# Decoder block with two gated attention branches and a convolutional gated feed-forward

A Trainium2 kernel in Tile, and a series of changes to it. Each change is traced through the code, then its result is given.

The kernel streams weight chunks from HBM through `raw` tiles (the first two head chunks through `gates`) and splits each into a float32r high part and remainder, so every large projection is three matmuls summed in PSUM. All matmul outputs come from eight `bank` slots; TensorE runs in written order under `manual_schedule`, while ScalarE and VectorE normalise, apply rotary factors, run the softmax and evacuate the banks, and GpSimd adds squares and does part of the forget chain. Keys are stored in `kT` as 64-token blocks 3, 2, 0, 1, and the second query tile is scored with its halves swapped, so `mask3`, `bias`, `V[:, 1]` and the `flip` in `values` follow that order. Two branches, one of them with a forget-gate bias, are gated, projected and added to the residual, and a gated feed-forward with a three-tap convolution ends the block. Data dependencies on tiles, the release of slots and a few explicit `after` edges order the engines.

## The inputs

The reference program's inputs, by name, type and shape:

~~~text
x: float32 [1, 256, 1024]
attn_norm_g: float32 [1, 1024]
w_in: float32 [1, 1024, 5128]
b_forget: float32 [1, 8]
b_gate: float32 [1, 2, 1024]
moba_q_norm_g: float32 [1, 64]
moba_k_norm_g: float32 [1, 64]
fox_q_norm_g: float32 [1, 64]
fox_k_norm_g: float32 [1, 64]
w_branch_moba: float32 [1, 512, 1024]
w_branch_fox: float32 [1, 512, 1024]
w_out: float32 [1, 1024, 1024]
ffn_norm_g: float32 [1, 1024]
w_ffn_up: float32 [1, 1024, 5632]
ffn_conv_w: float32 [1, 3, 2816]
ffn_conv_b: float32 [1, 2816]
w_ffn_down: float32 [1, 2816, 1024]
~~~

## The kernel

This version passes the check below.

~~~python
from contextlib import ExitStack
import numpy as np
import concourse.bass as bass
import concourse.tile as tile
from concourse import mybir
from concourse._compat import with_exitstack
F32 = mybir.dt.float32
F32R = mybir.dt.float32r
BF16 = mybir.dt.bfloat16
AF = mybir.ActivationFunctionType
ALU = mybir.AluOpType
AX = mybir.AxisListType
PSUM = bass.MemoryType.PSUM
DRAM = bass.MemoryType.DRAM
P = 128
S = 256
NT = 2
D = 1024
KT = D // P
HD = 64
NH = 8
W4 = 512
DFF = 2816
NF = DFF // P
EPS = 1e-6
BIG = 1e30
HALF = 8
RB, HB, AHEAD = 3, 6, 5
NWARM = 9
SOON = 45
GAPS = (160, 96)
QUARTERS = ((0, 1), (3, 2))
HX = S + 8
HEADW = HX + 2 * W4
C_G2, C_BG, C_CW, C_CB, C_QG, C_BF, C_GR = 0, 8, 24, 90, 112, 116, 124
C_END = 156
@with_exitstack
def decoder_block(ctx, tc, a, out):
    nc = tc.nc
    sb = ctx.enter_context(tc.tile_pool(name="sb", bufs=1))
    ps = ctx.enter_context(tc.tile_pool(name="ps", bufs=1, space=PSUM))
    dr = ctx.enter_context(tc.tile_pool(name="dr", bufs=1, space=DRAM))
    ctx.enter_context(tc.manual_schedule(engines={mybir.EngineType.PE}))
    def T(shape, tag, bufs=1, dt=F32):
        return sb.tile(shape, dt, tag=tag, bufs=bufs, name=tag)
    def flip(a):
        return a.rearrange("p (h c) -> p h c", h=2)[:, ::-1]
    def bank():
        return ps.tile([P, 512], F32, tag="bank", bufs=8, name="bank")
    def gap(tag, n):
        nc.gpsimd.memset(T([P, n // 4], tag), 0.0)
    def T16(n, tag, dt=F32R):
        t = T([P, n * S + 64], tag, 1, dt)
        return t[:, 4:4 + n * S].rearrange("p (k t) -> p k t", k=n)
    gap("gap0", GAPS[0])
    for tag in ("whi", "wlo"):
        T([P, 1088], tag, HB, F32R)
    gap("gap1", GAPS[1])
    for tag in ("xh", "xl", "oh", "ol"):
        T16(KT, tag)
    for tag in ("qT", "kT", "aT"):
        T16(4, tag)
    nc.scalar.preload_act_table_set("natural_log_exp_and_others")
    chunks = [("qkv", m, h) for m in range(4) for h in range(2)]
    chunks += [("wg", c) for c in range(KT)]
    chunks += [("wb", c) for c in range(4)]
    chunks += [("wo", c) for c in range(4)]
    for j in range(NF // 2):
        chunks += [("wu", 2 * j), ("wu", 2 * j + 1)]
        if j > 0:
            chunks.append(("wd", j - 1))
    chunks.append(("wd", NF // 2 - 1))
    units = [(("head", k), 0) for k in range(KT)] + [(c, h) for c in chunks for h in range(2)]
    pos = {u: i for i, u in enumerate(units)}
    split = {}
    loads = {}
    rs_done = []
    state = {"next": 0, "raw": None}
    def after(i, j):
        tc.add_manual_dep(i.ins, j.ins.name, mybir.DependencyInfo(mybir.DependencyClass.NoSync, mybir.DependencyReason.DATA), reason="order")
    def load(upto):
        while state["next"] <= min(upto, len(units) - 1):
            c, h = units[state["next"]]
            if c[0] == "head":
                k = c[1]
                if k < 2:
                    raw = gates[:, 4 * k:4 * k + 4].rearrange("p a b t -> p (a b t)")
                    for s0, s1 in ((0, HX + W4), (HX + W4, HEADW)):
                        loads[c] = nc.sync.dma_start(raw[:, s0:s1], a["head"][k][:, s0:s1])
                    x, g, raw = raw[:, 0:S], raw[:, S:S + 1], raw[:, HX:HEADW]
                    nc.gpsimd.tensor_copy(xT[:, k], x)
                else:
                    if k % 2 == 0:
                        state["raw"] = T([P, 2048], "raw", RB)
                    raw = state["raw"][:, k % 2 * 1024:(k % 2 + 1) * 1024]
                    x, g = xT[:, k], g1[:, k:k + 1]
                    nc.sync.dma_start(x, a["head"][k][:, 0:S])
                    loads[c] = nc.sync.dma_start(raw, a["head"][k][:, HX:HEADW])
                xlo = split_x(k, x, g)
                at, n = 44, 2 if k < 2 else 1
            else:
                at, n = 44 if c[0] == "qkv" else 0, 1
                if h == 0:
                    src = a[c[0]]
                    for j in c[1:]:
                        src = src[j]
                    state["raw"] = T([P, 2048], "raw", RB)
                    loads[c] = nc.sync.dma_start(state["raw"], src)
                raw = state["raw"][:, h * 1024:(h + 1) * 1024]
            hi = T([P, 1088], "whi", HB, F32R)[:, at:at + 1024]
            lo = T([P, 1088], "wlo", HB, F32R)[:, at:at + 1024]
            w = 1024 // n
            for j in range(n):
                s = slice(j * w, (j + 1) * w)
                i = nc.scalar.activation(hi[:, s], raw[:, s], AF.Copy)
                d = nc.vector.tensor_tensor(lo[:, s], raw[:, s], hi[:, s].bitcast(F32), op=ALU.subtract)
                if (c, h) == (("qkv", 0, 1), 0):
                    after(i, rs_done[0])
                    after(d, rs_done[1])
                if c[0] == "head" and j == 0:
                    after(d, xlo)
            if c[0] == "head":
                square_x(k, x, i)
            split[c, h] = (hi, lo)
            state["next"] += 1
    def use(c, h):
        load(min(pos[c, h] + AHEAD, KT + 1) if c[0] == "head" else pos[c, h] + AHEAD)
        return split.pop((c, h))
    gates = T([P, KT, 2, S], "gates")
    sm = T([P, C_END], "sm")
    g1 = T([P, KT], "g1")
    nc.scalar.dma_start(g1, a["g1"])
    def col(c, n=1):
        return sm[:, c:c + n]
    xT = T([P, KT, S], "xT")
    xh = T16(KT, "xh")
    xl = T16(KT, "xl")
    xss = T([P, 2, S], "xss")
    xsq = []
    def split_x(k, x, g):
        if k < 2:
            nc.vector.tensor_scalar_mul(xh[:, k], x, g)
        else:
            nc.scalar.activation(xh[:, k], x, AF.Copy, scale=g)
        return nc.vector.scalar_tensor_tensor(xl[:, k], x, g, xh[:, k].bitcast(F32), op0=ALU.mult, op1=ALU.subtract)
    def square_x(k, x, i):
        sq = T([P, 512], "sq", 2)[:, 0:S]
        after(nc.scalar.activation(sq, x, AF.Square), i)
        if k == 1:
            nc.gpsimd.tensor_tensor(xss[:, 1], xsq[0], sq, op=ALU.add)
        elif k > 1:
            nc.gpsimd.tensor_tensor(xss[:, k % 2], xss[:, (k + 1) % 2], sq, op=ALU.add)
        xsq.append(sq)
    warm = nc.const_aps.tensor(1.0, (P, 512), BF16)
    wp = bank()
    for j in range(NWARM):
        nc.tensor.matmul(wp, warm[:, 0:P], warm, start=True, stop=True)
    load(5)
    ones1 = T([P, 1], "ones1")
    nc.vector.memset(ones1, 1.0)
    cst = T([P, 840], "cst")
    ident = cst[:, 0:128]
    tri = cst[:, 128:256]
    ones = cst[:, 256:384]
    mask3 = cst[:, 384:768]
    cos2 = cst[:, 768:832].rearrange("p (t c) -> p t c", t=NT)
    sel = cst[:, 832:840]
    wfr = T([P, KT, NH], "wfr")
    wfg = T([P, KT, 32], "wfg")
    nc.gpsimd.memset(wfg, 0.0)
    gq = T([P, 2], "gq")
    def tables():
        for t, n in ((sm, "smalls"), (cst, "consts"), (wfr, "wf")):
            after(nc.sync.dma_start(t, a[n]), loads["head", KT - 1])
        nc.vector.tensor_scalar_mul(gq, sm[:, C_QG:C_QG + 4:2], -HD ** -0.5)
        nc.vector.tensor_tensor(wfg[:, :, 0:NH], wfr, g1[:, :, None].to_broadcast([P, KT, NH]), op=ALU.mult)
    def rsqrt_mean(dst, ss, n, shape, tag, bufs=2):
        w = T([P, 3] + shape, tag, bufs)
        v, y, t = w[:, 0], w[:, 1], w[:, 2]
        nc.vector.tensor_scalar(v, ss, 1.0 / n, EPS, op0=ALU.mult, op1=ALU.add)
        i = nc.scalar.activation(t, v, AF.Ln), nc.scalar.activation(y, t, AF.Exp, scale=-0.5)
        nc.vector.scalar_tensor_tensor(t, v, -0.5, y, op0=ALU.mult, op1=ALU.mult)
        nc.vector.tensor_tensor(t, t, y, op=ALU.mult)
        d = nc.vector.scalar_tensor_tensor(dst, t, 1.5, y, op0=ALU.add, op1=ALU.mult)
        return i + (d,)
    rs = T([P, NT], "rs")
    rope = []
    def norm1():
        ssp = bank()
        for t in range(NT):
            nc.tensor.matmul(ssp[:, t:t + 1], xss[:, 1, t * P:(t + 1) * P], ones1, start=True, stop=True)
        rs_done.extend(rsqrt_mean(rs, ssp[:, 0:NT], D, [NT], "rsv")[1:])
        for i in range(2):
            gr = sm[:, C_GR + 16 * i:C_GR + 16 * (i + 1)][:, None, :].to_broadcast([P, NT, 16])
            rc = T([P, NT, 16], f"rc{i}")
            rsn = T([P, NT, 16], f"rsn{i}")
            nc.vector.tensor_tensor(rc, cos2[:, :, 0:16], gr, op=ALU.mult)
            nc.vector.tensor_tensor(rsn, cos2[:, :, 16:32], gr, op=ALU.mult)
            rope.append((rc, rsn))
    V = T([P, NT, 2 * W4], "V")
    def project_qk(k, pts):
        wh, wl = use(("head", k), 0)
        for m, pt in enumerate(pts):
            rh, rl = wh[:, m * W4:(m + 1) * W4], wl[:, m * W4:(m + 1) * W4]
            for i, (lhs, rhs) in enumerate(((xh, rh), (xl, rh), (xh, rl))):
                for t in range(NT):
                    nc.tensor.matmul(pt[t], lhs[:, k, t * P:(t + 1) * P], rhs, start=(k == 0 and i == 0), stop=(k == KT - 1 and i == 2))
    def project(m, pt, h):
        for hh in range(2):
            wh, wl = use(("qkv", m - 2, h), hh)
            for k2 in range(2):
                k = 4 * h + 2 * hh + k2
                rh, rl = wh[:, k2 * 512:(k2 + 1) * 512], wl[:, k2 * 512:(k2 + 1) * 512]
                for i, (lhs, rhs) in enumerate(((xh, rh), (xl, rh), (xh, rl))):
                    for t in range(NT):
                        nc.tensor.matmul(pt[t], lhs[:, k, t * P:(t + 1) * P], rhs, start=(k == 0 and i == 0), stop=(k == KT - 1 and i == 2))
    def finish_v(pt, m):
        c = slice(m * W4, (m + 1) * W4)
        nc.scalar.activation(V[:, 0, c], pt[0], AF.Copy, scale=rs[:, 0:1])
        for r, q in (halves, halves[::-1]):
            nc.scalar.activation(V[r, 1, c], pt[1][q], AF.Copy, scale=rs[q, 1:2])
    def finish_qk(br, pts):
        n = len(pts)
        ss = T([P, 2, NT, NH], "ss", 2)[:, 0:n]
        for m, (isk, pt) in enumerate(pts):
            for t in range(NT):
                sq = T([P, W4], "sq", 2)
                nc.scalar.activation(sq, pt[t], AF.Square, scale=rs[:, t:t + 1])
                nc.vector.tensor_reduce(ss[:, m, t], sq.rearrange("p (h d) -> p h d", h=NH), axis=AX.X, op=ALU.add)
        f = T([P, 2, NT, NH], "qf", 2)[:, 0:n]
        rsqrt_mean(f.rearrange("p m t h -> p (m t h)"), ss.rearrange("p m t h -> p (m t h)"), HD, [n * NT * NH], "qfv")
        nc.vector.tensor_tensor(f, f, rs[:, None, :, None].to_broadcast([P, n, NT, NH]), op=ALU.mult)
        qns = []
        for m, (isk, pt) in enumerate(pts):
            qn = T([P, NT, NH, HD], "qn", 2)
            qns.append(qn)
            for t in range(NT):
                nc.vector.tensor_tensor(qn[:, t], pt[t].rearrange("p (h d) -> p h d", h=NH),
                                        f[:, m, t, :, None].to_broadcast([P, NH, HD]), op=ALU.mult)
            if br == 0:
                rc, rsn = rope[isk]
                p1 = T([P, NT, NH, 16], "p1", 1)
                p2 = T([P, NT, NH, 16], "p2", 1)
                x16 = qn[:, :, :, 0:16]
                nc.vector.tensor_tensor(p1, x16, rc[:, :, None, :].to_broadcast([P, NT, NH, 16]), op=ALU.mult)
                nc.vector.tensor_tensor(p2, x16, rsn[:, :, None, :].to_broadcast([P, NT, NH, 16]), op=ALU.mult)
                nc.vector.tensor_tensor(qn[:, :, :, 0:8], p1[:, :, :, 0:8], p2[:, :, :, 8:16], op=ALU.add)
                nc.vector.tensor_tensor(qn[:, :, :, 8:16], p1[:, :, :, 8:16], p2[:, :, :, 0:8], op=ALU.add)
        return qns
    qT = T16(4, "qT", F32)
    kT = T16(4, "kT", F32)
    halves = (slice(0, HD), slice(HD, P))
    def turn_qk(qn, br, isk):
        g = col(C_QG + 2 * br + 1) if isk else gq[:, br:br + 1]
        tp = banks()
        for t in range(NT):
            for b in range(4):
                for h, r in enumerate(halves):
                    src = qn[r, t, 2 * b:2 * b + 2].rearrange("p h d -> p (h d)")
                    nc.tensor.transpose(tp[h][:, (4 * t + b) * HD:(4 * t + b + 1) * HD], src, ident[r, r])
        dst = (kT if isk else qT).rearrange("p b (m c) -> p m b c", m=4)
        places = (slice(2, 0, -1), slice(3, None, -3)) if isk else (slice(0, 4, 2), slice(1, 4, 2))
        for h in range(2):
            src = tp[h].rearrange("p (t b c) -> p t b c", t=NT, b=4)
            nc.scalar.activation(dst[:, places[h]], src, AF.Copy, scale=g)
    rsB = T([P, S], "rsB")
    bias = T([P, NH, 384], "bias")
    cc = T([P, NT, NH], "cc")
    fg = {}
    def forget_a():
        fp = bank()
        for k in range(KT):
            r = slice(32 * (k % 4), 32 * (k % 4 + 1))
            nc.tensor.matmul(fp[r, :S], wfg[:, k], xT[:, k], start=(k < 4), stop=(k >= 4))
        rp = fp[:, S:]
        for t in range(NT):
            nc.tensor.matmul(rp[:, t * P:(t + 1) * P], rs[:, t:t + 1].to_broadcast([P, P]), ident, start=True, stop=True)
        fs = gates[:, 0, 0]
        nc.vector.tensor_copy(fs, fp[:, :S])
        nc.vector.tensor_copy(rsB, rp)
        fg["fs"] = fs
    def row(i):
        return gates[:NH, i // 2, i % 2]
    def forget_b():
        ft = bank()[:NH, 0:S]
        nc.tensor.matmul(ft, sel, fg["fs"], start=True, stop=True)
        nc.vector.tensor_tensor(row(1), ft, rsB[:NH], op=ALU.mult)
    def forget_chain():
        bf = col(C_BF)[:NH]
        z, az, e, u, l, d, r = (row(i) for i in range(1, 8))
        nc.scalar.activation(az, z, AF.Abs, bias=bf)
        nc.scalar.activation(e, az, AF.Exp, scale=-1.0)
        nc.vector.tensor_scalar_add(u, e, 1.0)
        nc.scalar.activation(l, u, AF.Ln)
        nc.scalar.activation(r, l, AF.Exp, scale=-1.0)
        nc.vector.scalar_tensor_tensor(d, u, -1.0, e, op0=ALU.add, op1=ALU.subtract)
        nc.gpsimd.tensor_tensor(d, d, r, op=ALU.mult)
        nc.gpsimd.tensor_tensor(l, l, d, op=ALU.subtract)
        nc.vector.tensor_scalar(z, z, bf, 0.0, op0=ALU.add, op1=ALU.min)
        nc.gpsimd.tensor_tensor(z, z, l, op=ALU.subtract)
        cT = T([NH, S], "cT")
        nc.vector.tensor_tensor_scan(cT, nc.const_aps.tensor(1.0, (NH, S), F32), z, 0.0, ALU.mult, ALU.add)
        swapped = T([NH, P], "cS")
        for c in range(2):
            nc.gpsimd.tensor_copy(swapped[:, c * HD:(c + 1) * HD], cT[:, S - (c + 1) * HD:S - c * HD])
        cd = dr.tile([NH, S], F32, name="cd")
        nc.gpsimd.dma_start(cd, cT)
        cB = gates[:, 4:].rearrange("p a b t -> p (a b) t")
        nc.gpsimd.dma_start(cB, bass.AP(tensor=cd.tensor, offset=cd.offset, ap=[[0, P], [S, NH], [1, S]]))
        fg.update(cS=(cT[:, 0:P], swapped), cB=cB)
    def forget_c():
        cp = bank()[:, 0:16]
        for t in range(NT):
            nc.tensor.transpose(cp[:, t * NH:(t + 1) * NH], fg["cS"][t], ident[:NH, :NH])
        nc.vector.tensor_copy(cc, cp.rearrange("p (t h) -> p t h", t=NT))
    def forget_bias():
        for j, (kb, t) in enumerate([(0, 0), (1, 1), (0, 1)]):
            dst = bias[:, :, j * P:(j + 1) * P]
            src = fg["cB"][:, :, kb * P:(kb + 1) * P]
            if kb:
                d4, src = (v.rearrange("p n (h c) -> p n h c", h=2) for v in (dst, src))
                nc.vector.tensor_tensor(d4, src[:, :, ::-1], cc[:, t, :, None, None].to_broadcast([P, NH, 2, HD]), op=ALU.subtract)
            else:
                nc.vector.tensor_tensor(dst, src, cc[:, t, :, None].to_broadcast([P, NH, P]), op=ALU.subtract)
            if j != 2:
                nc.vector.tensor_tensor(dst, dst, mask3[:, None, j * P:(j + 1) * P].to_broadcast([P, NH, P]), op=ALU.add)
    oh = T16(KT, "oh")
    ol = T16(KT, "ol")
    probs = {}
    last_exp = []
    def scores(br, pairs):
        if len(pairs) == 2:
            sps = [banks() for _ in pairs]
            at = [((0, 0), (0, P)), ((1, 0), (1, P))]
        else:
            sps = [banks() for _ in range(3)]
            at = [((0, 0), (0, P)), ((0, 3 * P), (1, 0)), ((2, 0), (1, S)), ((2, P), (2, S))]
        def piece(n, t, j):
            b, o = at[n][t]
            return sps[b][j][:, o:o + (t + 1) * P]
        for t in range(NT):
            for n, pair in enumerate(pairs):
                for c, q in enumerate(QUARTERS[t]):
                    seen, unseen = (slice(0, (q + 1) * HD), slice((q + 1) * HD, P)) if t == 0 else (slice((3 - q) * HD, S), slice(0, (3 - q) * HD))
                    keys = slice(seen.start + (1 - t) * P, seen.stop + (1 - t) * P)
                    for j, r in enumerate(halves):
                        nc.tensor.matmul(piece(n, t, j)[halves[c], seen], qT[r, pair, q * HD:(q + 1) * HD], kT[r, pair, keys], start=True, stop=True)
                    if q % 2 == 0:
                        for j, r in enumerate(halves):
                            nc.tensor.matmul(piece(n, t, j)[halves[c], unseen], warm[r, 0:HD], warm[r, 0:HD], start=True, stop=True)
        for n, pair in enumerate(pairs):
            softmax(br, pair, [[piece(n, t, j) for t in range(NT)] for j in range(2)])
    def softmax(br, pair, sps):
        s = T([P, 2, 384], "s", 4)
        nm = T([P, 2, 2], "nm", 4)
        l = T([P, 2, 2], "l", 4)
        for j in range(2):
            h = 2 * pair + j
            sp = sps[j]
            for i, c in enumerate((slice(0, 128), slice(128, 384))):
                nc.vector.tensor_tensor_reduce(s[:, j, c], sp[i], mask3[:, c] if br == 0 else bias[:, h, c],
                                               scale=1.0, scalar=3e38, op0=ALU.add, op1=ALU.min, accum_out=nm[:, j, i:i + 1])
            for i, c in enumerate((slice(0, 128), slice(128, 384))):
                last_exp[:] = [nc.scalar.activation(s[:, j, c], s[:, j, c], AF.Exp, scale=-1.0, bias=nm[:, j, i:i + 1], accum_out=l[:, j, i:i + 1])]
        r = T([P, 2, 2], "r", 4)
        nc.vector.reciprocal(r, l)
        for j in range(2):
            for i, c in enumerate((slice(0, 128), slice(128, 384))):
                nc.vector.tensor_scalar_mul(s[:, j, c], s[:, j, c], r[:, j, i:i + 1])
        probs[br, pair] = s
    def turn(br):
        pT = T([P, 4, 2, 384], "pT")
        tps = [banks() for _ in range(3)]
        for g in range(24):
            pair, j, b = g // 6, g // 3 % 2, g % 3
            s = probs[br, pair]
            for h, r in enumerate(halves):
                nc.tensor.transpose(tps[g // 8][h][:, g % 8 * HD:(g % 8 + 1) * HD], s[r, j, b * P:(b + 1) * P], ident[r, r])
        dst = pT.rearrange("p q j (b h c) -> p h (q j b) c", b=3, h=2)
        for i in range(3):
            for h in range(2):
                nc.scalar.activation(dst[:, h, 8 * i:8 * i + 8], tps[i][h].rearrange("p (g c) -> p g c", g=8), AF.Copy)
        for pair in range(4):
            probs[br, pair] = pT[:, pair]
    def values(br):
        ops, first = banks(), bank()
        firsts = first.rearrange("p (b t) -> p b t", b=8)
        def product(o, r, k, b, c, pair, j, start, stop):
            vc = br * W4 + (2 * pair + j) * HD
            p = probs[br, pair][:, j, b * P:(b + 1) * P]
            p = flip(p) if b else p.rearrange("p (h c) -> p h c", h=2)
            nc.tensor.matmul(o, V[r, k, vc:vc + HD], p[r, c], start=start, stop=stop)
        one, both = slice(0, 1), slice(0, 2)
        for k, b, c, t in ((0, 0, slice(1, 2), slice(HD, P)), (0, 2, both, slice(P, S)), (1, 1, slice(1, 2), slice(P + HD, S))):
            for pair in range(4):
                for j, m in enumerate(halves):
                    o = ops[pair // 2][m, pair % 2 * S + t.start:pair % 2 * S + t.stop]
                    product(o, slice(0, P), k, b, c, pair, j, b == 0 and pair % 2 == 0, False)
        for pair in range(4):
            for j, m in enumerate(halves):
                o = ops[pair // 2][m, pair % 2 * S + P:pair % 2 * S + P + HD]
                product(firsts[m, pair], halves[0], 0, 0, one, pair, j, pair == 0, pair == 3)
                product(o, halves[1], 1, 1, one, pair, j, False, pair % 2 == 1)
        for o, b, t in ((firsts[:, 0:4], 0, slice(0, HD)),) + tuple((ops[i].rearrange("p (b t) -> p b t", b=2)[:, :, HD:], 2 * i, slice(HD, S)) for i in range(2)):
            b = slice(4 * br + b, 4 * br + b + o.shape[1])
            nc.scalar.activation(oh[:, b, t], o, AF.Copy)
            nc.vector.tensor_tensor(ol[:, b, t], o, oh[:, b, t].bitcast(F32), op=ALU.subtract)
    def twin(kind, c, dst, mh, ml, late=False, between=None):
        for h in range(2):
            wh, wl = use((kind, c), h)
            turns = [(i, k4) for k4 in range(4) for i in range(2)] if late and h else [(i, k4) for i in range(2) for k4 in range(4)]
            for i, k4 in turns:
                o = dst[:, i * S:(i + 1) * S]
                k = 4 * h + k4
                w = slice(k4 * 256 + i * P, k4 * 256 + (i + 1) * P)
                nc.tensor.matmul(o, wh[:, w], mh[:, k], start=(k == 0 and i == 0), stop=False)
                nc.tensor.matmul(o, wh[:, w], ml[:, k], start=False, stop=False)
                nc.tensor.matmul(o, wl[:, w], mh[:, k], start=False, stop=(k == KT - 1 and i == 1))
            if h == 0 and between:
                between()
    def gate(c):
        gp = bank()
        twin("wg", c, gp, xh, xl)
        nc.vector.tensor_tensor(gates[:, c], gp.rearrange("p (b t) -> p b t", b=2), rsB[:, None, :].to_broadcast([P, 2, S]), op=ALU.mult)
    def gate_sigmoid(c):
        for br in range(2):
            i = nc.scalar.activation(gates[:, c, br], gates[:, c, br], AF.Sigmoid, bias=col(C_BG + br * KT + c))
            after(i, last_exp[0])
        return i
    def soon():
        return tc.high_priority(offset=SOON)
    def banks():
        return [bank() for _ in range(NT)]
    pq, pk, pv = banks(), banks(), banks()
    for k in range(KT):
        project_qk(k, (pq, pk))
        if k == 2:
            tables()
    with soon():
        norm1()
        qn, kn = finish_qk(0, ((0, pq), (1, pk)))
    project(2, pv, 0)
    project(2, pv, 1)
    finish_v(pv, 0)
    pq, pk, pv = banks(), banks(), banks()
    project(3, pq, 0)
    project(3, pq, 1)
    turn_qk(qn, 0, 0)
    with soon():
        forget_a()
    turn_qk(kn, 0, 1)
    with soon():
        qn, = finish_qk(1, ((0, pq),))
    project(4, pk, 0)
    with soon():
        forget_b()
        scores(0, (0, 1))
    forget_chain()
    project(4, pk, 1)
    with soon():
        kn, = finish_qk(1, ((1, pk),))
        scores(0, (2, 3))
    project(5, pv, 0)
    project(5, pv, 1)
    finish_v(pv, 1)
    gate(0)
    with soon():
        forget_c()
        forget_bias()
    turn(0)
    gate(1)
    values(0)
    turn_qk(qn, 1, 0)
    turn_qk(kn, 1, 1)
    gate(2)
    with soon():
        scores(1, (0, 1, 2, 3))
    gate(3)
    gate(4)
    gate(5)
    gate(6)
    turn(1)
    gate(7)
    values(1)
    sig = [gate_sigmoid(c) for c in range(KT)]
    tables = [nc.scalar.preload_act_table_set("natural_log_exp_and_others")]
    for i in sig:
        after(tables[0], i)
    mh = T16(KT, "xh")
    ml = T16(KT, "xl")
    for c in range(4):
        bp = banks()
        for br in range(2):
            wh, wl = use(("wb", c), br)
            for j in range(2):
                o = bp[j][:, br * S:(br + 1) * S]
                for k in range(4):
                    w = slice(k * 256 + j * P, k * 256 + (j + 1) * P)
                    nc.tensor.matmul(o, wh[:, w], oh[:, 4 * br + k], start=(k == 0), stop=False)
                    nc.tensor.matmul(o, wh[:, w], ol[:, 4 * br + k], start=False, stop=False)
                    nc.tensor.matmul(o, wl[:, w], oh[:, 4 * br + k], start=False, stop=(k == 3))
        for j in range(2):
            b = 2 * c + j
            m2 = T([P, 2, S], "sq", 2)
            nc.vector.tensor_tensor(m2, bp[j].rearrange("p (b t) -> p b t", b=2), gates[:, b], op=ALU.mult)
            nc.vector.tensor_tensor(m2[:, 0], m2[:, 0], m2[:, 1], op=ALU.add)
            nc.scalar.activation(mh[:, b], m2[:, 0], AF.Copy)
            nc.vector.tensor_tensor(ml[:, b], m2[:, 0], mh[:, b].bitcast(F32), op=ALU.subtract)
    hh = T16(KT, "oh")
    hl = T16(KT, "ol")
    acc = [bank() for _ in range(4)]
    x1 = xT
    sqs = T([P, S], "sqs")
    for c in range(4):
        for h in range(2):
            wh, wl = use(("wo", c), h)
            j = 2 * (c % 2) + h
            for i in range(2):
                o = acc[j][:, i * S:(i + 1) * S]
                for k4 in range(4):
                    k = 4 * (c // 2) + k4
                    w = slice(k4 * 256 + i * P, k4 * 256 + (i + 1) * P)
                    nc.tensor.matmul(o, wh[:, w], mh[:, k], start=(k == 0 and i == 0), stop=False)
                    nc.tensor.matmul(o, wh[:, w], ml[:, k], start=False, stop=False)
                    nc.tensor.matmul(o, wl[:, w], mh[:, k], start=False, stop=(k == KT - 1 and i == 1))
            if c >= 2:
                xx = x1[:, 2 * j:2 * j + 2]
                nc.vector.tensor_tensor(xx, acc[j].rearrange("p (b t) -> p b t", b=2), xx, op=ALU.add)
                for b in (2 * j, 2 * j + 1):
                    g = col(C_G2 + b)
                    nc.scalar.activation(hh[:, b], x1[:, b], AF.Copy, scale=g)
                    nc.vector.scalar_tensor_tensor(hl[:, b], x1[:, b], g, hh[:, b].bitcast(F32), op0=ALU.mult, op1=ALU.subtract)
                sq = T([P, 2, S], "sq", 2)
                nc.scalar.activation(sq, xx, AF.Square)
                if j == 0:
                    nc.gpsimd.tensor_tensor(sqs, sq[:, 0], sq[:, 1], op=ALU.add)
                else:
                    nc.gpsimd.tensor_tensor(sqs, sqs, sq[:, 0], op=ALU.add)
                    nc.gpsimd.tensor_tensor(sqs, sqs, sq[:, 1], op=ALU.add)
    sp = bank()
    rs2 = T([P, S], "rs2")
    acts = {}
    def up(f):
        up_ = bank()
        twin("wu", f, up_, hh, hl, f == 0, norm2 if f == 1 else None)
        return up_
    def norm2():
        nc.tensor.matmul(sp[:, 0:S], ones, sqs, start=True, stop=True)
        i = rsqrt_mean(rs2, sp[:, 0:S], D, [S], "s", 4)
        after(i[0], tables[0])
        tables.append(nc.scalar.preload_act_table_set("silu_and_others"))
        after(tables[1], i[1])
    def finish_up(f, up_):
        ev = T([P, 2, S], "sq", 2)
        nc.vector.tensor_tensor(ev, up_.rearrange("p (b t) -> p b t", b=2), rs2[:, None, :].to_broadcast([P, 2, S]), op=ALU.mult)
        u, g = ev[:, 0], ev[:, 1]
        w = T([P, 3, S], "s", 4)
        cv, sl, av = w[:, 0], w[:, 1], w[:, 2]
        nc.scalar.activation(cv, g, AF.Identity, scale=col(C_CW + 2 * NF + f), bias=col(C_CB + f))
        nc.vector.scalar_tensor_tensor(cv[:, 1:], g[:, 0:S - 1], col(C_CW + NF + f), cv[:, 1:], op0=ALU.mult, op1=ALU.add)
        nc.vector.scalar_tensor_tensor(cv[:, 2:], g[:, 0:S - 2], col(C_CW + f), cv[:, 2:], op0=ALU.mult, op1=ALU.add)
        i = nc.scalar.activation(sl, cv, AF.Silu)
        if f < 2:
            after(i, tables[1])
        nc.vector.tensor_tensor(av, u, sl, op=ALU.mult)
        if f % 2 == 0:
            acts[f // 2] = T16(4, ("qT", "kT", "aT")[f // 2 % 3])
        ah, al = acts[f // 2][:, f % 2], acts[f // 2][:, 2 + f % 2]
        nc.scalar.activation(ah, av, AF.Copy)
        nc.vector.tensor_tensor(al, av, ah.bitcast(F32), op=ALU.subtract)
    acc = [bank() for _ in range(5)]
    yy = T([P, KT, S], "gates")
    def down(p):
        ac = acts.pop(p)
        last = p == NF // 2 - 1
        w2 = [use(("wd", p), h) for h in range(2)]
        order = [(h, d) for d in ((0, 1), (2, 3), (4, 5), (6,), (7,)) for h in range(2)] if last else [(h, (d,)) for h in range(2) for d in range(KT)]
        for h, ds in order:
            wh, wl = w2[h]
            ah, al = ac[:, h], ac[:, 2 + h]
            for d in ds:
                b = 4 if d == 7 else d // 2
                c = d % 2 if d < 6 else 0
                o = acc[b][:, c * S:(c + 1) * S]
                w = slice(d * P, (d + 1) * P)
                nc.tensor.matmul(o, wh[:, w], ah, start=(p == 0 and h == 0 and c == 0), stop=False)
                nc.tensor.matmul(o, wh[:, w], al, start=False, stop=False)
                nc.tensor.matmul(o, wl[:, w], ah, start=False, stop=(last and h == 1 and d == ds[-1]))
            if last and h == 1:
                n = len(ds)
                y = yy[:, ds[0]:ds[0] + n]
                nc.vector.tensor_tensor(y, acc[b][:, 0:n * S].rearrange("p (b t) -> p b t", b=n), x1[:, ds[0]:ds[0] + n], op=ALU.add)
                nc.sync.dma_start(out[:, ds[0]:ds[0] + n], y)
    for j in range(NF // 2):
        u = up(2 * j)
        if j > 0:
            finish_up(2 * j, u)
        v = up(2 * j + 1)
        if j == 0:
            finish_up(0, u)
        finish_up(2 * j + 1, v)
        if j > 0:
            down(j - 1)
    down(NF // 2 - 1)
def _layout(i):
    f = np.float32
    x = i["x"][0]
    w = i["w_in"][0]
    k128 = lambda m: m.reshape(-1, P, m.shape[1]).transpose(1, 0, 2)
    c = np.ascontiguousarray
    a = {}
    qkv = w[:, :6 * W4].reshape(2, 4, P, 6, W4)
    a["qkv"] = c(qkv[:, :, :, 2:].transpose(3, 0, 2, 1, 4).reshape(4, 2, P, 2048))
    a["head"] = c(np.concatenate([x.T.reshape(KT, P, S), np.tile(i["attn_norm_g"][0].reshape(KT, P, 1), (1, 1, 8)), qkv[:, :, :, 0:2].reshape(KT, P, 2 * W4)], 2))
    a["wf"] = c(k128(w[:, 6 * W4:6 * W4 + NH]))
    wg = w[:, 6 * W4 + NH:].reshape(KT, P, 2, KT, P)
    a["wg"] = c(wg.transpose(3, 1, 0, 2, 4).reshape(KT, P, 2048))
    wb = np.concatenate([i["w_branch_moba"][0], i["w_branch_fox"][0]]).reshape(KT, P, 4, 256)
    a["wb"] = c(wb.transpose(2, 1, 0, 3).reshape(4, P, 2048))
    wo = i["w_out"][0].reshape(2, 4, P, 2, 2, 256)
    a["wo"] = c(wo.transpose(0, 3, 2, 4, 1, 5).reshape(4, P, 2048))
    wu = i["w_ffn_up"][0].reshape(KT, P, 2, NF, P)
    a["wu"] = c(wu.transpose(3, 1, 0, 2, 4).reshape(NF, P, 2048))
    a["wd"] = c(i["w_ffn_down"][0].reshape(NF // 2, 2, P, D).transpose(0, 2, 1, 3).reshape(NF // 2, P, 2048))
    sm = np.empty((P, C_END), f)
    a["g1"] = c(i["attn_norm_g"][0].reshape(KT, P).T)
    sm[:, C_G2:C_G2 + 8] = i["ffn_norm_g"][0].reshape(KT, P).T
    sm[:, C_BG:C_BG + 16] = i["b_gate"][0].reshape(2 * KT, P).T
    sm[:, C_CW:C_CW + 66] = i["ffn_conv_w"][0].reshape(3 * NF, P).T
    sm[:, C_CB:C_CB + 22] = i["ffn_conv_b"][0].reshape(NF, P).T
    gm = ["moba_q_norm_g", "moba_k_norm_g", "fox_q_norm_g", "fox_k_norm_g"]
    for j, n in enumerate(gm):
        sm[0:64, C_QG + j] = sm[64:128, C_QG + j] = i[n][0]
        if j < 2:
            sm[0:16, C_QG + j] = sm[64:80, C_QG + j] = 1.0
            sm[:, C_GR + 16 * j:C_GR + 16 * (j + 1)] = i[n][0][None, 0:16]
    sm[:, C_BF:C_BF + 8] = 0.0
    sm[0:8, C_BF] = i["b_forget"][0]
    a["smalls"] = sm
    cs = np.zeros((P, 840), f)
    cs[:, 0:128] = np.eye(P)
    tri = np.tril(np.ones((P, P), f))
    cs[:, 128:256] = tri.T
    cs[:, 256:384] = 1.0
    mask = np.where(tri > 0, f(0), f(BIG))
    cs[:, 384:512] = mask
    cs[:, 512:640] = np.roll(mask, (64, 64), (0, 1))
    inv = np.power(f(500000.0), -np.arange(HALF, dtype=f) * f(2.0) / f(16)).astype(f)
    ang = np.arange(S, dtype=f)[:, None] * inv[None]
    co, si = np.cos(ang), np.sin(ang)
    tab = np.concatenate([co, co, si, -si], 1).reshape(NT, P, 32).transpose(1, 0, 2)
    cs[:, 768:832] = tab.reshape(P, 64)
    cs[np.arange(P) % 32 < NH, 832 + np.arange(P)[np.arange(P) % 32 < NH] % 32] = 1.0
    a["consts"] = cs
    return a
def kernel(**inputs):
    import concourse.bacc as bacc
    from concourse.bass_utils import run_bass_kernel_spmd
    inputs = {k: np.asarray(v) for k, v in inputs.items()}
    arrays = _layout(inputs)
    nc = bacc.Bacc("TRN2", target_bir_lowering=False, num_devices=1, dynamic_dma_scratch_size=4096)
    args = {n: nc.dram_tensor("in_" + n, v.shape, mybir.dt.from_np(v.dtype), kind="ExternalInput").ap() for n, v in arrays.items()}
    out = nc.dram_tensor("out_0", (P, KT, S), F32, kind="ExternalOutput").ap()
    with tile.TileContext(nc) as tc:
        decoder_block(tc, args, out)
    r = run_bass_kernel_spmd(nc, [{"in_" + n: v for n, v in arrays.items()}], core_ids=[0])
    return np.ascontiguousarray(r.results[0]["out_0"].transpose(2, 1, 0)).reshape(1, S, D)
~~~

## The check

Each version is built for the chip and then run in the instruction-level simulator with its race detector on. The run must end, and the outputs must be finite and agree with the reference within bounds. A version can fail by a data race (a PSUM bank conflict among them), a semaphore race, a deadlock, NaN or inf, wrong values, a read of memory that it has not written, or a refusal by the build. The simulator fills memory that was never written with NaN and refuses most reads of bytes that still belong to an earlier tile. Tile gives a tile its slot at its first write; tiles of one tag take their slots in the order in which the code first writes them, while other ready work may be reordered; a deadlock over slots is found when the kernel is built.

## Change 1, to the kernel above

~~~diff
--- before.py
+++ after.py
@@ -160,7 +160,6 @@
     nc.vector.memset(ones1, 1.0)
     cst = T([P, 840], "cst")
     ident = cst[:, 0:128]
-    tri = cst[:, 128:256]
     ones = cst[:, 256:384]
     mask3 = cst[:, 384:768]
     cos2 = cst[:, 768:832].rearrange("p (t c) -> p t c", t=NT)
@@ -172,6 +171,9 @@
     def tables():
         for t, n in ((sm, "smalls"), (cst, "consts"), (wfr, "wf")):
             after(nc.sync.dma_start(t, a[n]), loads["head", KT - 1])
+        nc.gpsimd.memset(sel_wide.bitcast(F32), 0.0)
+        nc.gpsimd.tensor_copy(sel_wide[:, 0:NH], sel)
+        nc.gpsimd.tensor_copy(one_hot, ident)
         nc.vector.tensor_scalar_mul(gq, sm[:, C_QG:C_QG + 4:2], -HD ** -0.5)
         nc.vector.tensor_tensor(wfg[:, :, 0:NH], wfr, g1[:, :, None].to_broadcast([P, KT, NH]), op=ALU.mult)
     def rsqrt_mean(dst, ss, n, shape, tag, bufs=2):
@@ -185,11 +187,16 @@
         return i + (d,)
     rs = T([P, NT], "rs")
     rope = []
+    flat = T16(4, "aT")
+    one_hot, sel_wide = flat[:, 2, 0:P], flat[:, 2, P:2 * P]
+    rsh, rsl = flat[:, 3, 0:NT], flat[:, 3, NT:2 * NT]
     def norm1():
         ssp = bank()
         for t in range(NT):
             nc.tensor.matmul(ssp[:, t:t + 1], xss[:, 1, t * P:(t + 1) * P], ones1, start=True, stop=True)
         rs_done.extend(rsqrt_mean(rs, ssp[:, 0:NT], D, [NT], "rsv")[1:])
+        nc.gpsimd.tensor_copy(rsh, rs)
+        nc.gpsimd.tensor_tensor(rsl, rs, rsh.bitcast(F32), op=ALU.subtract)
         for i in range(2):
             gr = sm[:, C_GR + 16 * i:C_GR + 16 * (i + 1)][:, None, :].to_broadcast([P, NT, 16])
             rc = T([P, NT, 16], f"rc{i}")
@@ -269,6 +276,10 @@
     fg = {}
     def forget_a():
         fp = bank()
+        rp = fp[:, S:]
+        for t in range(NT):
+            for r in (rsh, rsl):
+                nc.tensor.matmul(rp[:, t * P:(t + 1) * P], r[:, t:t + 1].to_broadcast([P, P]), one_hot, start=(r is rsh), stop=(r is rsl))
         for k in range(KT):
             r = slice(32 * (k % 4), 32 * (k % 4 + 1))
             nc.tensor.matmul(fp[r, :S], wfg[:, k], xT[:, k], start=(k < 4), stop=(k >= 4))
@@ -383,28 +394,27 @@
         for pair in range(4):
             probs[br, pair] = pT[:, pair]
     def values(br):
-        ops, first = banks(), bank()
-        firsts = first.rearrange("p (b t) -> p b t", b=8)
+        ops = banks()
+        o4 = [o.rearrange("p (h b t) -> p h b t", h=2, b=4) for o in ops]
         def product(o, r, k, b, c, pair, j, start, stop):
             vc = br * W4 + (2 * pair + j) * HD
             p = probs[br, pair][:, j, b * P:(b + 1) * P]
             p = flip(p) if b else p.rearrange("p (h c) -> p h c", h=2)
             nc.tensor.matmul(o, V[r, k, vc:vc + HD], p[r, c], start=start, stop=stop)
-        one, both = slice(0, 1), slice(0, 2)
-        for k, b, c, t in ((0, 0, slice(1, 2), slice(HD, P)), (0, 2, both, slice(P, S)), (1, 1, slice(1, 2), slice(P + HD, S))):
+        one, two, both, full = slice(0, 1), slice(1, 2), slice(0, 2), slice(0, P)
+        for i, k, b, c in ((0, 0, 0, two), (1, 0, 2, both), (1, 1, 1, two)):
             for pair in range(4):
                 for j, m in enumerate(halves):
-                    o = ops[pair // 2][m, pair % 2 * S + t.start:pair % 2 * S + t.stop]
-                    product(o, slice(0, P), k, b, c, pair, j, b == 0 and pair % 2 == 0, False)
+                    product(o4[i][m, c, pair], full, k, b, c, pair, j, b != 1 and pair == 0, False)
         for pair in range(4):
             for j, m in enumerate(halves):
-                o = ops[pair // 2][m, pair % 2 * S + P:pair % 2 * S + P + HD]
-                product(firsts[m, pair], halves[0], 0, 0, one, pair, j, pair == 0, pair == 3)
-                product(o, halves[1], 1, 1, one, pair, j, False, pair % 2 == 1)
-        for o, b, t in ((firsts[:, 0:4], 0, slice(0, HD)),) + tuple((ops[i].rearrange("p (b t) -> p b t", b=2)[:, :, HD:], 2 * i, slice(HD, S)) for i in range(2)):
-            b = slice(4 * br + b, 4 * br + b + o.shape[1])
-            nc.scalar.activation(oh[:, b, t], o, AF.Copy)
-            nc.vector.tensor_tensor(ol[:, b, t], o, oh[:, b, t].bitcast(F32), op=ALU.subtract)
+                product(o4[0][m, 0, pair], halves[0], 0, 0, one, pair, j, False, pair == 3)
+                product(o4[1][m, 0, pair], halves[1], 1, 1, one, pair, j, False, pair == 3)
+        b = slice(4 * br, 4 * br + 4)
+        for i in range(2):
+            h, l = (v[:, b, i * P:(i + 1) * P].rearrange("p b (h t) -> p h b t", h=2) for v in (oh, ol))
+            nc.scalar.activation(h, o4[i], AF.Copy)
+            nc.vector.tensor_tensor(l, o4[i], h.bitcast(F32), op=ALU.subtract)
     def twin(kind, c, dst, mh, ml, late=False, between=None):
         for h in range(2):
             wh, wl = use((kind, c), h)
@@ -416,8 +426,8 @@
                 nc.tensor.matmul(o, wh[:, w], mh[:, k], start=(k == 0 and i == 0), stop=False)
                 nc.tensor.matmul(o, wh[:, w], ml[:, k], start=False, stop=False)
                 nc.tensor.matmul(o, wl[:, w], mh[:, k], start=False, stop=(k == KT - 1 and i == 1))
-            if h == 0 and between:
-                between()
+                if h and between and (i, k4) == turns[0]:
+                    between()
     def gate(c):
         gp = bank()
         twin("wg", c, gp, xh, xl)
@@ -445,9 +455,9 @@
     pq, pk, pv = banks(), banks(), banks()
     project(3, pq, 0)
     project(3, pq, 1)
-    turn_qk(qn, 0, 0)
     with soon():
         forget_a()
+    turn_qk(qn, 0, 0)
     turn_qk(kn, 0, 1)
     with soon():
         qn, = finish_qk(1, ((0, pq),))
@@ -537,6 +547,11 @@
                 else:
                     nc.gpsimd.tensor_tensor(sqs, sqs, sq[:, 0], op=ALU.add)
                     nc.gpsimd.tensor_tensor(sqs, sqs, sq[:, 1], op=ALU.add)
+    sqr = T([P, NH, 384], "bias", 1, F32R)
+    sqh, sql, ones_r = sqr[:, 0, 0:S], sqr[:, 1, 0:S], sqr[:, 2, 0:P]
+    nc.gpsimd.tensor_copy(ones_r, ones)
+    nc.scalar.activation(sqh, sqs, AF.Copy)
+    nc.gpsimd.tensor_tensor(sql, sqs, sqh.bitcast(F32), op=ALU.subtract)
     sp = bank()
     rs2 = T([P, S], "rs2")
     acts = {}
@@ -545,7 +560,8 @@
         twin("wu", f, up_, hh, hl, f == 0, norm2 if f == 1 else None)
         return up_
     def norm2():
-        nc.tensor.matmul(sp[:, 0:S], ones, sqs, start=True, stop=True)
+        nc.tensor.matmul(sp[:, 0:S], ones_r, sqh, start=True, stop=False)
+        nc.tensor.matmul(sp[:, 0:S], ones_r, sql, start=False, stop=True)
         i = rsqrt_mean(rs2, sp[:, 0:S], D, [S], "s", 4)
         after(i[0], tables[0])
         tables.append(nc.scalar.preload_act_table_set("silu_and_others"))
~~~

The change computes `rp` additionally from split float32r operands in the `aT` slot, moves `forget_a` ahead of `turn_qk(qn, 0, 0)`, repacks `values` into two banks, and splits norm2's sum in the `bias` slot. Two things are to be checked: whether each `start` flag in `values` and `forget_a` clears no partial sum still accumulating, and whether the `aT` and `bias` slots are free when rewritten.

In `values`, `o4[i]` views one bank as two query halves, four pairs and 64 columns, and head `j` owns the two quadrants of `halves[j]`. `start` is `b != 1 and pair == 0`, so each bank gets one `start` per head, on its first matmul there. The Trainium skill ("PSUM — Partial Sum Buffer") says this clears the bank's written-bits over those quadrants. Pairs 1 to 3 and the `o4[0][m, 0, pair]` products then overwrite clear columns, and the `b == 1` products add to set ones. In `forget_a`, each half of `rp` closes with `rsl` before the next `start`, the `k < 4` starts fall in four different quadrants, and the `ident` matmuls follow `k == 7`. No open sum is cleared.

`flat` holds the one "aT" slot. `tables` and `norm1` write the parts that the `rp` matmuls over `one_hot` read, and those matmuls are its last readers. The next tile of that tag is written at `f == 4` in `finish_up`, after that release. `sqr` takes the "bias" slot, whose old tile is last read by `softmax` under `scores(1, (0, 1, 2, 3))`, work that depends on nothing from `sqr`. Both waits end with a free slot.

Verdict: it passes the check.

Result: the version passed the check.

## Change 2, on top of change 1

~~~diff
--- before.py
+++ after.py
@@ -160,6 +160,7 @@
     nc.vector.memset(ones1, 1.0)
     cst = T([P, 840], "cst")
     ident = cst[:, 0:128]
+    tri = cst[:, 128:256]
     ones = cst[:, 256:384]
     mask3 = cst[:, 384:768]
     cos2 = cst[:, 768:832].rearrange("p (t c) -> p t c", t=NT)
@@ -171,9 +172,6 @@
     def tables():
         for t, n in ((sm, "smalls"), (cst, "consts"), (wfr, "wf")):
             after(nc.sync.dma_start(t, a[n]), loads["head", KT - 1])
-        nc.gpsimd.memset(sel_wide.bitcast(F32), 0.0)
-        nc.gpsimd.tensor_copy(sel_wide[:, 0:NH], sel)
-        nc.gpsimd.tensor_copy(one_hot, ident)
         nc.vector.tensor_scalar_mul(gq, sm[:, C_QG:C_QG + 4:2], -HD ** -0.5)
         nc.vector.tensor_tensor(wfg[:, :, 0:NH], wfr, g1[:, :, None].to_broadcast([P, KT, NH]), op=ALU.mult)
     def rsqrt_mean(dst, ss, n, shape, tag, bufs=2):
@@ -283,19 +281,16 @@
         for k in range(KT):
             r = slice(32 * (k % 4), 32 * (k % 4 + 1))
             nc.tensor.matmul(fp[r, :S], wfg[:, k], xT[:, k], start=(k < 4), stop=(k >= 4))
-        rp = fp[:, S:]
-        for t in range(NT):
-            nc.tensor.matmul(rp[:, t * P:(t + 1) * P], rs[:, t:t + 1].to_broadcast([P, P]), ident, start=True, stop=True)
-        fs = gates[:, 0, 0]
-        nc.vector.tensor_copy(fs, fp[:, :S])
+        nc.scalar.activation(flat[:, 0], fp[:, :S], AF.Copy)
+        nc.vector.tensor_tensor(flat[:, 1], fp[:, :S], flat[:, 0].bitcast(F32), op=ALU.subtract)
         nc.vector.tensor_copy(rsB, rp)
-        fg["fs"] = fs
     def row(i):
         return gates[:NH, i // 2, i % 2]
     def forget_b():
-        ft = bank()[:NH, 0:S]
-        nc.tensor.matmul(ft, sel, fg["fs"], start=True, stop=True)
-        nc.vector.tensor_tensor(row(1), ft, rsB[:NH], op=ALU.mult)
+        ft = bank()[:, 0:S]
+        for i in range(2):
+            nc.tensor.matmul(ft, sel_wide, flat[:, i], start=(i == 0), stop=(i == 1))
+        nc.vector.tensor_tensor(row(1), ft[:NH], rsB[:NH], op=ALU.mult)
     def forget_chain():
         bf = col(C_BF)[:NH]
         z, az, e, u, l, d, r = (row(i) for i in range(1, 8))
~~~

The change drops the three gpsimd writes from `tables`, keeps one `rp` computation, and has `forget_b` multiply `sel_wide` with the split sums in `flat`. Two things are to be checked: whether every byte of `one_hot` and `sel_wide` that a matmul reads has been written before, and whether `rp` keeps its values through the `fp` matmuls that set `start` in the same bank.

`one_hot` is `flat[:, 2, 0:P]` and `sel_wide` is `flat[:, 2, P:2 * P]`, together all 256 columns of row 2. The diff deletes the `memset` and both `tensor_copy` lines that filled that row. The writers that remain are `norm1`, which fills `rsh` and `rsl` in columns 0 to 3 of row 3, and `forget_a`, which fills `flat[:, 0]` and `flat[:, 1]`. `norm1` makes the first write and so gives `flat` its slot. `forget_a` then opens with four `rp` matmuls whose moving operand is `one_hot`: 128 columns, 512 bytes per partition, unwritten. The read breaks there. `forget_b` reading `sel_wide` is a second fault, met later because TensorE follows written order. A chip would multiply leftover bytes in place of an identity, so the harm is not only the simulator's rule.

For `rp`, each half has its `rsh` and `rsl` products before `k = 0`. The `k < 4` starts clear written-bits, not data, as the Trainium skill ("PSUM — Partial Sum Buffer") states, so this place keeps what it was given. What it was given comes from unwritten memory.

Verdict: it reads memory that it has not written, or goes out of bounds.

Result: the version read memory that it had not written, or went out of bounds.

~~~text
RuntimeError: Attempt to read data for sbuf tensor aT_178 (id: 41) accessed memory that's uninitialized
~~~

## Change 3, to the kernel above

~~~diff
--- before.py
+++ after.py
@@ -339,15 +339,10 @@
             b, o = at[n][t]
             return sps[b][j][:, o:o + (t + 1) * P]
         for t in range(NT):
+            ts, us = slice(t * P, (t + 1) * P), slice(0, (t + 1) * P)
             for n, pair in enumerate(pairs):
-                for c, q in enumerate(QUARTERS[t]):
-                    seen, unseen = (slice(0, (q + 1) * HD), slice((q + 1) * HD, P)) if t == 0 else (slice((3 - q) * HD, S), slice(0, (3 - q) * HD))
-                    keys = slice(seen.start + (1 - t) * P, seen.stop + (1 - t) * P)
-                    for j, r in enumerate(halves):
-                        nc.tensor.matmul(piece(n, t, j)[halves[c], seen], qT[r, pair, q * HD:(q + 1) * HD], kT[r, pair, keys], start=True, stop=True)
-                    if q % 2 == 0:
-                        for j, r in enumerate(halves):
-                            nc.tensor.matmul(piece(n, t, j)[halves[c], unseen], warm[r, 0:HD], warm[r, 0:HD], start=True, stop=True)
+                for j, r in enumerate(halves):
+                    nc.tensor.matmul(piece(n, t, j), qT[r, pair, ts], kT[r, pair, us], start=True, stop=True)
         for n, pair in enumerate(pairs):
             softmax(br, pair, [[piece(n, t, j) for t in range(NT)] for j in range(2)])
     def softmax(br, pair, sps):
~~~

The change replaces the per-quarter score matmuls and `warm` fillers with one matmul per head and query tile over contiguous slices of `qT` and `kT`. Two things are to be checked: whether columns `us` of `kT`, as `turn_qk` places them, are the keys that `mask3` and `bias` assume, and whether the query rows of `piece` have the order that `values` expects.

In `turn_qk`, `tp[h]` holds for tile `t` the 64-token block `2t + h`. For keys, `places` is `(slice(2, 0, -1), slice(3, None, -3))`: blocks 0 and 2 go to column groups 2 and 1, blocks 1 and 3 to groups 3 and 0. `kT` therefore reads blocks 3, 2, 0, 1. At `t = 0`, `us` is `slice(0, 128)`, which is tokens 192 to 255 and then 128 to 191. `mask3[:, 0:128]`, the first block of `bias` and `V[:, 0]` all take those columns as tokens 0 to 127. Queries 0 to 127 are scored against future keys, and the weights multiply other tokens' values.

At `t = 1`, `us` covers 3, 2, 0, 1, as the masks assume. `qT` is in token order, so `ts` puts block 2 on partitions 0 to 63. `np.roll(mask, (64, 64), (0, 1))` expects block 3 there, so row `p` of block 2 sees `p + 1` future keys of block 3, and `flip` sends its result to block 3's columns. Both query tiles come out wrong.

Verdict: it gives wrong values.

Result: the version gave wrong values.

~~~text
output 0 (1, 256, 1024): relative error 1.385e+00 (under 2e-2 is asked for); farthest at (0, 149, 617): 30.898298263549805 for -53.39474105834961
~~~

## Change 4, to the kernel above

~~~diff
--- before.py
+++ after.py
@@ -383,28 +383,19 @@
         for pair in range(4):
             probs[br, pair] = pT[:, pair]
     def values(br):
-        ops, first = banks(), bank()
-        firsts = first.rearrange("p (b t) -> p b t", b=8)
-        def product(o, r, k, b, c, pair, j, start, stop):
-            vc = br * W4 + (2 * pair + j) * HD
-            p = probs[br, pair][:, j, b * P:(b + 1) * P]
-            p = flip(p) if b else p.rearrange("p (h c) -> p h c", h=2)
-            nc.tensor.matmul(o, V[r, k, vc:vc + HD], p[r, c], start=start, stop=stop)
-        one, both = slice(0, 1), slice(0, 2)
-        for k, b, c, t in ((0, 0, slice(1, 2), slice(HD, P)), (0, 2, both, slice(P, S)), (1, 1, slice(1, 2), slice(P + HD, S))):
-            for pair in range(4):
-                for j, m in enumerate(halves):
-                    o = ops[pair // 2][m, pair % 2 * S + t.start:pair % 2 * S + t.stop]
-                    product(o, slice(0, P), k, b, c, pair, j, b == 0 and pair % 2 == 0, False)
-        for pair in range(4):
-            for j, m in enumerate(halves):
-                o = ops[pair // 2][m, pair % 2 * S + P:pair % 2 * S + P + HD]
-                product(firsts[m, pair], halves[0], 0, 0, one, pair, j, pair == 0, pair == 3)
-                product(o, halves[1], 1, 1, one, pair, j, False, pair % 2 == 1)
-        for o, b, t in ((firsts[:, 0:4], 0, slice(0, HD)),) + tuple((ops[i].rearrange("p (b t) -> p b t", b=2)[:, :, HD:], 2 * i, slice(HD, S)) for i in range(2)):
-            b = slice(4 * br + b, 4 * br + b + o.shape[1])
-            nc.scalar.activation(oh[:, b, t], o, AF.Copy)
-            nc.vector.tensor_tensor(ol[:, b, t], o, oh[:, b, t].bitcast(F32), op=ALU.subtract)
+        for pp in range(2):
+            op = bank()
+            for i, c in enumerate((slice(0, 256), slice(256, 384))):
+                for q in range(2):
+                    pair = 2 * pp + q
+                    for j, r in enumerate(halves):
+                        vc = br * W4 + (2 * pair + j) * HD
+                        nc.tensor.matmul(op[r, q * S + i * P:(q + 1) * S], V[:, i, vc:vc + HD], probs[br, pair][:, j, c],
+                                         start=(i == 0 and q == 0), stop=(i == 1 and q == 1))
+            b = slice(4 * br + 2 * pp, 4 * br + 2 * pp + 2)
+            o2 = op.rearrange("p (b t) -> p b t", b=2)
+            nc.scalar.activation(oh[:, b], o2, AF.Copy)
+            nc.vector.tensor_tensor(ol[:, b], o2, oh[:, b].bitcast(F32), op=ALU.subtract)
     def twin(kind, c, dst, mh, ml, late=False, between=None):
         for h in range(2):
             wh, wl = use((kind, c), h)
@@ -644,7 +635,7 @@
     cs[:, 256:384] = 1.0
     mask = np.where(tri > 0, f(0), f(BIG))
     cs[:, 384:512] = mask
-    cs[:, 512:640] = np.roll(mask, (64, 64), (0, 1))
+    cs[:, 640:768] = mask
     inv = np.power(f(500000.0), -np.arange(HALF, dtype=f) * f(2.0) / f(16)).astype(f)
     ang = np.arange(S, dtype=f)[:, None] * inv[None]
     co, si = np.cos(ang), np.sin(ang)
~~~

The change makes `values` multiply whole 128-key blocks into one bank per two pairs, and moves the second causal mask in `consts` to columns 640 to 768. Two things are to be checked: whether the query and key order of `probs` from `scores` matches `V[:, i]` and the columns of `op`, and whether `mask3` hides every key that a query must not see.

`QUARTERS[1]` is `(3, 2)`, so for tile 1 the score partitions hold query block 3 and then block 2, and the key columns run blocks 3, 2, 0, 1, as `turn_qk` stores them. After `turn`, `probs` columns 128:256 weigh tokens 192 to 255 and 128 to 191, and columns 256:384 weigh tokens 0 to 127. The new loop multiplies `slice(0, 256)` by `V[:, 0]`, which holds tokens 0 to 127, so columns 128:256 meet the wrong values. It multiplies `slice(256, 384)` by `V[:, 1]`, which `finish_v` filled with tokens 192 to 255 and 128 to 191, again the wrong ones. With no `flip`, block 3's results also land in block 2's columns of `op`.

`consts` columns 512:640 are now zero, so `mask3[:, 128:256]` hides nothing over blocks 3 and 2, and `forget_bias` adds that zero block too. Query 192, on partition 0, keeps 63 later keys. In branch 0 the mask now in 640:768 also hides tokens 1 to 127 from it. Tile 0 is untouched, but attention for queries 128 to 255 is wrong.

Verdict: it gives wrong values.

Result: the version gave wrong values.

~~~text
output 0 (1, 256, 1024): relative error 9.883e-01 (under 2e-2 is asked for); farthest at (0, 218, 228): -48.50391387939453 for 36.84774398803711
~~~

## Change 5, on top of change 1

~~~diff
--- before.py
+++ after.py
@@ -283,19 +283,16 @@
         for k in range(KT):
             r = slice(32 * (k % 4), 32 * (k % 4 + 1))
             nc.tensor.matmul(fp[r, :S], wfg[:, k], xT[:, k], start=(k < 4), stop=(k >= 4))
-        rp = fp[:, S:]
-        for t in range(NT):
-            nc.tensor.matmul(rp[:, t * P:(t + 1) * P], rs[:, t:t + 1].to_broadcast([P, P]), ident, start=True, stop=True)
-        fs = gates[:, 0, 0]
-        nc.vector.tensor_copy(fs, fp[:, :S])
+        nc.scalar.activation(flat[:, 0], fp[:, :S], AF.Copy)
+        nc.vector.tensor_tensor(flat[:, 1], fp[:, :S], flat[:, 0].bitcast(F32), op=ALU.subtract)
         nc.vector.tensor_copy(rsB, rp)
-        fg["fs"] = fs
     def row(i):
         return gates[:NH, i // 2, i % 2]
     def forget_b():
-        ft = bank()[:NH, 0:S]
-        nc.tensor.matmul(ft, sel, fg["fs"], start=True, stop=True)
-        nc.vector.tensor_tensor(row(1), ft, rsB[:NH], op=ALU.mult)
+        ft = bank()[:, 0:S]
+        for i in range(2):
+            nc.tensor.matmul(ft, sel_wide, flat[:, i], start=(i == 0), stop=(i == 1))
+        nc.vector.tensor_tensor(row(1), ft[:NH], rsB[:NH], op=ALU.mult)
     def forget_chain():
         bf = col(C_BF)[:NH]
         z, az, e, u, l, d, r = (row(i) for i in range(1, 8))
~~~

The change keeps only the float32r computation of `rp`, splits the forget sums into `flat[:, 0]` and `flat[:, 1]`, and has `forget_b` multiply both by `sel_wide`. Two things are to be checked: whether `rp` stays complete while the later `fp` matmuls set `start` in its bank, and whether all of `sel_wide` and `flat` is written, in a form the matmul accepts, before `forget_b` reads it.

`rp = fp[:, S:]` is columns 256 to 511. For each `t`, `rsh` with `start` and `rsl` with `stop` fill 128 columns, and the second `t` starts only when the first sum is complete. Next, `k = 0` to 3 set `start` on `fp[r, :S]` in four different 32-partition quadrants, and `k = 4` to 7 add in the same quadrants. By the Trainium skill ("PSUM — Partial Sum Buffer"), `start` clears written-bits, not data, and these matmuls write columns 0 to 255. `nc.vector.tensor_copy(rsB, rp)` therefore reads the finished values.

`tables` runs at `k == 2`. Its `memset` covers all 128 columns of `sel_wide`, and the `tensor_copy` then puts `sel` into columns 0 to 7. `wfg` is zeroed beyond its 8 heads, so the four quadrants leave all 128 partitions of `fp[:, :S]` written. The `activation` and `tensor_tensor` fill every column of `flat[:, 0]` and `flat[:, 1]`. Both matmul operands are float32r views of the `T16(4, "aT")` tile, and `sel_wide` holds only 0 and 1. Tile dependencies place these writes before `forget_b`, which uses `ft[:NH]`.

Verdict: it passes the check.

Result: the version passed the check.

## Change 6, on top of change 5

~~~diff
--- before.py
+++ after.py
@@ -308,30 +308,22 @@
         nc.gpsimd.tensor_tensor(z, z, l, op=ALU.subtract)
         cT = T([NH, S], "cT")
         nc.vector.tensor_tensor_scan(cT, nc.const_aps.tensor(1.0, (NH, S), F32), z, 0.0, ALU.mult, ALU.add)
-        swapped = T([NH, P], "cS")
-        for c in range(2):
-            nc.gpsimd.tensor_copy(swapped[:, c * HD:(c + 1) * HD], cT[:, S - (c + 1) * HD:S - c * HD])
         cd = dr.tile([NH, S], F32, name="cd")
         nc.gpsimd.dma_start(cd, cT)
         cB = gates[:, 4:].rearrange("p a b t -> p (a b) t")
         nc.gpsimd.dma_start(cB, bass.AP(tensor=cd.tensor, offset=cd.offset, ap=[[0, P], [S, NH], [1, S]]))
-        fg.update(cS=(cT[:, 0:P], swapped), cB=cB)
+        fg.update(cT=cT, cB=cB)
     def forget_c():
         cp = bank()[:, 0:16]
         for t in range(NT):
-            nc.tensor.transpose(cp[:, t * NH:(t + 1) * NH], fg["cS"][t], ident[:NH, :NH])
+            nc.tensor.transpose(cp[:, t * NH:(t + 1) * NH], fg["cT"][:, t * P:(t + 1) * P], ident[:NH, :NH])
         nc.vector.tensor_copy(cc, cp.rearrange("p (t h) -> p t h", t=NT))
     def forget_bias():
-        for j, (kb, t) in enumerate([(0, 0), (1, 1), (0, 1)]):
+        for j, (kb, t) in enumerate([(0, 0), (0, 1), (1, 1)]):
             dst = bias[:, :, j * P:(j + 1) * P]
-            src = fg["cB"][:, :, kb * P:(kb + 1) * P]
-            if kb:
-                d4, src = (v.rearrange("p n (h c) -> p n h c", h=2) for v in (dst, src))
-                nc.vector.tensor_tensor(d4, src[:, :, ::-1], cc[:, t, :, None, None].to_broadcast([P, NH, 2, HD]), op=ALU.subtract)
-            else:
-                nc.vector.tensor_tensor(dst, src, cc[:, t, :, None].to_broadcast([P, NH, P]), op=ALU.subtract)
-            if j != 2:
-                nc.vector.tensor_tensor(dst, dst, mask3[:, None, j * P:(j + 1) * P].to_broadcast([P, NH, P]), op=ALU.add)
+            nc.vector.tensor_tensor(dst, fg["cB"][:, :, kb * P:(kb + 1) * P], cc[:, t, :, None].to_broadcast([P, NH, P]), op=ALU.subtract)
+            if j != 1:
+                nc.vector.tensor_tensor(dst, dst, mask3[:, None, 0:128].to_broadcast([P, NH, P]), op=ALU.add)
     oh = T16(KT, "oh")
     ol = T16(KT, "ol")
     probs = {}
~~~

The change removes `swapped`, transposes `cT` directly in `forget_c`, and builds `bias` in the block order (0, 0), (0, 1), (1, 1) with one mask. Two things are to be checked: whether each block of `bias` holds the keys that `scores` puts in those columns, and whether the rows of `cc` follow the query order that `QUARTERS` gives the score partitions.

`turn_qk` stores keys as blocks 3, 2, 0, 1, and `softmax` adds `bias[:, h, 128:384]` to tile 1's scores in that order. Columns 128:256 thus meet tokens 192 to 255 and 128 to 191, and columns 256:384 meet tokens 0 to 127. The new list puts `(0, 1)` at `j = 1`: forget terms of tokens 0 to 127, with no mask, because of `if j != 1`. It puts `(1, 1)` at `j = 2`: terms of tokens 128 to 255, plus `mask3[:, None, 0:128]`. Query 192 sits on partition 0. It keeps 63 later keys, 193 to 255, and mask row 0 hides tokens 1 to 127 from it. The remaining keys carry other keys' forget terms.

`forget_c` now leaves token `128 + p` on partition `p` of `cc[:, 1]`, while `QUARTERS[1] = (3, 2)` puts block 3 first. The rows do not match. Both blocks subtract the same `cc` element along a row, though, and normalising by `l` cancels a row constant, so the key order decides. Branch 1 is wrong for queries 128 to 255.

Verdict: it gives wrong values.

Result: the version gave wrong values.

~~~text
output 0 (1, 256, 1024): relative error 7.884e-01 (under 2e-2 is asked for); farthest at (0, 173, 48): -51.737300872802734 for 17.671987533569336
~~~

## Change 7, on top of change 5

~~~diff
--- before.py
+++ after.py
@@ -452,9 +452,9 @@
     pq, pk, pv = banks(), banks(), banks()
     project(3, pq, 0)
     project(3, pq, 1)
+    turn_qk(qn, 0, 0)
     with soon():
         forget_a()
-    turn_qk(qn, 0, 0)
     turn_qk(kn, 0, 1)
     with soon():
         qn, = finish_qk(1, ((0, pq),))
@@ -544,11 +544,6 @@
                 else:
                     nc.gpsimd.tensor_tensor(sqs, sqs, sq[:, 0], op=ALU.add)
                     nc.gpsimd.tensor_tensor(sqs, sqs, sq[:, 1], op=ALU.add)
-    sqr = T([P, NH, 384], "bias", 1, F32R)
-    sqh, sql, ones_r = sqr[:, 0, 0:S], sqr[:, 1, 0:S], sqr[:, 2, 0:P]
-    nc.gpsimd.tensor_copy(ones_r, ones)
-    nc.scalar.activation(sqh, sqs, AF.Copy)
-    nc.gpsimd.tensor_tensor(sql, sqs, sqh.bitcast(F32), op=ALU.subtract)
     sp = bank()
     rs2 = T([P, S], "rs2")
     acts = {}
@@ -557,8 +552,7 @@
         twin("wu", f, up_, hh, hl, f == 0, norm2 if f == 1 else None)
         return up_
     def norm2():
-        nc.tensor.matmul(sp[:, 0:S], ones_r, sqh, start=True, stop=False)
-        nc.tensor.matmul(sp[:, 0:S], ones_r, sql, start=False, stop=True)
+        nc.tensor.matmul(sp[:, 0:S], ones, sqs, start=True, stop=True)
         i = rsqrt_mean(rs2, sp[:, 0:S], D, [S], "s", 4)
         after(i[0], tables[0])
         tables.append(nc.scalar.preload_act_table_set("silu_and_others"))
~~~

The change puts `turn_qk(qn, 0, 0)` back before `forget_a` and returns norm2's sum to one float32 matmul of `ones` and `sqs`. Two things are to be checked: whether the `bank` slots can be granted in the new order of first writes without a cycle, and whether the matmul into `sp`, issued inside `twin`, reads a finished `sqs` and leaves the open sum in `up_` intact.

`bank` has 8 slots, and TensorE takes them in written order: `project(3, pq, ...)` has 2, then `turn_qk(qn, 0, 0)` asks for 2, `forget_a` for 1 and `turn_qk(kn, 0, 1)` for 2. `finish_qk(1, ((0, pq),))` needs a third tile of tag "qn", which has 2 slots, so `pq` drains only after the transposes of `turn_qk(qn, 0, 0)`. Those transposes can use the other 6 banks. The earlier `pq` and `pk` are drained by `finish_qk(0, ...)` and `pv` by `finish_v(pv, 0)`, all fed by matmuls issued before. ScalarE copies then empty the transpose banks. No request waits on TensorE work behind it, so no cycle forms.

`norm2` runs inside `up(1)`, after the first three matmuls of `h = 1`. `sqs` is built by seven GpSimd adds written earlier, and the matmul's dependency waits for the last. `sp` is a bank of its own, so its `start` clears no bits of `up_`, whose later matmuls keep adding. Four `acc` banks, two `up_` and `sp` make 7 of 8, and `rs2` is written before `finish_up(0, u)` reads it.

Verdict: it passes the check.

Result: the version passed the check.
